# A change to a kernel

A Trainium2 kernel in raw Bass. Each change is traced through the code before it is run; then its result is given, and at the end why.

## The inputs

From the reference program:

~~~python
D_MODEL = 1024
BATCH = 1
SEQ = 256
DEPTH = 1
D_RNN = 1344
RNN_BLOCKS = 16
RNN_BLOCK_W = D_RNN // RNN_BLOCKS
RNN_CONV_W = 4
LRU_C = 8.0
N_HEADS = 16
N_KV = 4
HEAD_DIM = 64
GROUP = N_HEADS // N_KV
CMP_LEN = 32
CMP_STRIDE = 16
CMP_HIDDEN = 128
SEL_LEN = 64
N_SELECT = 16
WINDOW = 512
Q_BLOCK = 64
D_FF = 3 * D_MODEL
FFN_CONV_W = 3
EPS = 1e-6
NEG = -1e30
FORCE = 1e6
DEPTH_2 = 2
N_MIXERS = 4
N_HEADS_2 = D_MODEL // HEAD_DIM
ROPE_THETA = 10000.0
RMS_EPS = 1e-6
NEG_INF = -1e30
ATTN_QBLOCK = 128
MOBA_BLOCK = 256
MOBA_TOPK = 3
MOBA_QCHUNK = 32
MLA_HEADS = N_HEADS_2
MLA_Q_LORA = 3 * D_MODEL // 8
MLA_KV_LORA = D_MODEL // 4
MLA_NOPE = HEAD_DIM
MLA_ROPE = HEAD_DIM // 2
MLA_V = HEAD_DIM
DIL_GROUPS = ((128, 1), (512, 4), (2048, 16))
DIL_HEADS = N_HEADS_2
DIL_BLOCK = 128
SB_HEADS = N_HEADS_2
SB_QBLOCK = 128
D_FF_2 = ((8 * D_MODEL // 3 + 255) // 256) * 256
CONV_WIDTH = 3
_drawn_inputs = setup_inputs
def setup_inputs(seed=0):
    out = dict(first_inputs(seed))
    for name, value in second_inputs(seed + 1).items():
        if name != "x":
            out[name + "_2"] = value
    return out
def setup_inputs(seed=0):
    import zlib
    import numpy as np
    out = dict(_drawn_inputs(seed))
    spreads = {}
    factors = {'norm1_g': 5.21,
     'rg_b_a': 8.0,
     'rg_b_x': 8.0,
     'q_norm_g': 8.0,
     'k_cmp_norm_g': 8.0,
     'k_slc_norm_g': 8.0,
     'k_win_norm_g': 8.0,
     'cmp_pe_k': 8.0,
     'norm2_g': 3.007,
     'ffn_conv_b': 2.933,
     'norm_mix_2': 6.633,
     'norm_ffn_2': 3.029,
     'norm_final_2': 2.842,
     'b_q_norm_2': 8.0,
     'b_kv_norm_2': 8.0,
     'ffn_conv_b_2': 4.299}
    for name, (base, spread) in spreads.items():
        noise = np.random.default_rng([zlib.crc32(name.encode()), seed]).standard_normal(out[name].shape)
        drawn = base * np.exp(spread * noise) if base else spread * noise
        out[name] = jnp.asarray(drawn.astype(out[name].dtype))
    for name, factor in factors.items():
        out[name] = (out[name] * factor).astype(out[name].dtype)
    return out
~~~

## The kernel

This version passes the check below. Parts that the changes do not touch are left out, as marked.

~~~python
import collections
from contextlib import ExitStack
import numpy as np
import concourse.bass as bass
from concourse import mybir
F32 = mybir.dt.float32
F32R = mybir.dt.float32r
BF16 = mybir.dt.bfloat16
ALU = mybir.AluOpType
ACT = mybir.ActivationFunctionType
AX = mybir.AxisListType
P = 128
S = 256
TT = S // P
D = 1024
DT = D // P
D_RNN, RNN_BLOCKS = 1344, 16
BW = D_RNN // RNN_BLOCKS
RT = -(-D_RNN // P)
LRU_C = 8.0
NH, NKV, HD = 16, 4, 64
# ... lines 22 to 25 left out
QL, KVL, ROPE = 384, 256, 32
# ... lines 27 to 35 left out
LAG = 2
# ... lines 37 to 48 left out
def gate_blocks():
    out = []
    for m in range(RT):
        first = m - m % 2
        for gate in range(2):
            out += [(gate, m, k) for k in range(first, min(first + 2, RT))]
# ... lines 55 to 57 left out
STAGES = [("kvc", 4), ("rgate", RT), ("w1", 4), ("rx", RT), ("g", 1), ("lru", -(-len(GATES) // 8)), ("k", 4), ("q", 8),
          ("v", 4), ("yr", RT), ("mg", 16), ("ao", 8), ("wo", 8),
          ("ffn0", 3 * FFN_BLOCKS[0]),
          ("v1", 8), ("qk1", 16), ("wo1", 8), ("ffn1", 3 * FFN_BLOCKS[1]),
          ("c2", 6), ("uv", 2), ("ukq", 8), ("wo2", 8), ("ffn2", 3 * FFN_BLOCKS[2])]
BASE, N_CHUNKS = {}, 0
for _name, _n in STAGES:
    BASE[_name] = N_CHUNKS
    N_CHUNKS += _n
SIZE = dict(STAGES)
# ... lines 68 to 78 left out
SMALL = [("norm", 7 * DT), ("ones", 2), ("eps", 3), ("ident", 128), ("mask", 128), ("cmpmask", TT * NC), ("rowok", TT), ("blk2", 2),
# ... lines 80 to 90 left out
TILE_STAGES = [("kvc", 4, "dve"), ("rgate", RT, "dve"), ("rx", RT, "dve"), ("lru", 2 * RT, "act"),
               ("k", 4, "dve"), ("q", 8, "dve"), ("ao", 8, "dve"),
               ("c2", 6, "dve")]
TILE0, TILE_OWNER = {}, []
for _name, _n, _who in TILE_STAGES:
    TILE0[_name] = len(TILE_OWNER)
# ... lines 97 to 110 left out
def build(nc, weight_stream, small_in, x_in, out):
    with ExitStack() as ctx:
# ... lines 113 to 124 left out
        r_high = sb("r_high", [P, RT, S], F32R)
        r_low = sb("r_low", [P, RT, S], F32R)
# ... lines 127 to 131 left out
        bank = [ctx.enter_context(nc.psum_tensor(f"bank{i}", [P, 512], F32)) for i in range(8)]
        acc = bank[4:8]
        def par(name, a=0, n=None):
            at, size = AT[name]
            return small[:, at + a:at + (size if n is None else a + n)]
# ... lines 137 to 166 left out
        o0 = arena[:, 2048:4096].rearrange("p (t h d) -> p t h d", t=TT, h=NH)
# ... lines 168 to 177 left out
        o1 = arena[:, 8192:10240].rearrange("p (t h d) -> p t h d", t=TT, h=NH)
# ... lines 179 to 186 left out
        o2 = arena[:, 10240:12288].rearrange("p (t h d) -> p t h d", t=TT, h=NH)
# ... lines 188 to 223 left out
        chunk_used = sem("chunk_used")
# ... lines 225 to 245 left out
        r_high_ready = sem("r_high_ready")
# ... lines 247 to 286 left out
        o_turned = sem("o_turned")
# ... lines 288 to 328 left out
        def tile_read(eng, stage, i):
            who, n = TILE_OWNER[TILE0[stage] + i]
# ... lines 331 to 334 left out
        MG_LATE = {MG_AT[2 * j + 1] + 1: MG_EARLY + j for j in range(SIZE["mg"] - MG_EARLY)}
# ... lines 336 to 347 left out
        def product_done(eng, kind, i):
            last = units_of(kind, i)[-1]
            if last % 8 == 7:
                eng.wait_ge(chunk_used, BASE["ukq"] + last // 8 + 1)
# ... lines 352 to 354 left out
        def latent_splits():
            out, at = collections.defaultdict(list), -1
            for q in range(-SIZE["uv"], SIZE["ukq"]):
# ... lines 358 to 365 left out
        class Banks:
            def __init__(self, scores, turned, outputs, spare=None, spare_from=NH):
                self.scores, self.turned, self.outputs = scores, turned, outputs
                self.spare, self.spare_from = spare, spare_from
            def turned_bank(self, i):
                if self.spare is not None and i >= self.spare_from and (i - self.spare_from) % 2 == 0:
                    return bank[self.spare]
                return bank[self.turned[i % len(self.turned)]]
            def turned_free(self, i):
                ring = 2 if self.spare is not None and i >= self.spare_from else len(self.turned)
# ... lines 376 to 379 left out
        def of(banks, i):
            return bank[banks[i % len(banks)]]
# ... lines 382 to 385 left out
        def acc_bank_done(eng, n, p):
            if p < 3:
                eng.wait_ge(acc_done, 3 * (n - 1) + p + 1)
            else:
                eng.wait_ge(chunk_used, NORM_CHUNKS[n])
# ... lines 391 to 398 left out
        def lru_product_done(eng, t):
            if ends_lru_chunk(t):
                eng.wait_ge(chunk_used, BASE["lru"] + LRU_ENDS[t] // 8 + 1)
            else:
                eng.wait_ge(lru_done, sum(not ends_lru_chunk(n) for n in range(t + 1)))
        def lru_posts(split, post):
            q = 0
            for t, (gate, m, _) in enumerate(LRU_GROUPS):
                post(t, gate, m)
                while q < SIZE["lru"] and (LRU_ENDS[t] >= 8 * q + 7 or t == len(LRU_GROUPS) - 1):
# ... lines 409 to 454 left out
        def _(pe):
            mm = nc.tensor.matmul
            def split_product(out_ap, c, col, high, low, start, stop):
                wh = w_high[:, c % RING, col:col + P]
                wl = w_low[:, c % RING, col:col + P]
                mm(out_ap, wh, high, start=start, stop=False, skip_group_check=True)
                mm(out_ap, wh, low, start=False, stop=False, skip_group_check=True)
                return mm(out_ap, wl, high, start=False, stop=stop, skip_group_check=True)
            def moving_product(out_ap, c, col, n, high, low, start, stop):
                wh = w_high[:, c % RING, col:col + n]
                wl = w_low[:, c % RING, col:col + n]
                mm(out_ap, high, wh, start=start, stop=False, skip_group_check=True)
                mm(out_ap, high, wl, start=False, stop=False, skip_group_check=True)
                return mm(out_ap, low, wh, start=False, stop=stop, skip_group_check=True)
            def chunk_here(c, turn=0):
                pe.wait_ge(low_ready, turn + c + 1)
            def tile_bank(t):
                if t >= TILE_BANKS:
                    who, n = TILE_OWNER[t - TILE_BANKS]
                    pe.wait_ge(tile_free[who], n)
                return bank[t % TILE_BANKS]
            def two_tiles(first, second, c, n):
                chunk_here(c + 1)
                for k in range(DT):
                    if k % 2 == 0:
                        pe.wait_ge(h_low_ready, H_N[n] + k // 2 + 1)
                    for out_ap, at in ((first, c), (second, c + 1)):
# ... lines 482 to 493 stand in the diff
                    for k in range(DT):
                        if i == 0 and h_wait:
                            h_wait(k)
                        last = split_product(b[:, 0:S], c, k * P, high[:, k, :], low[:, k, :],
                                             k == 0, k == DT - 1)
                        if inside:
                            inside(i, k)
                    last.then_inc(chunk_used, 1)
                    if after:
                        after(i)
            def rows_of_bank(c, p, high, low, first, last):
                for m in (2 * p, 2 * p + 1):
                    ins = split_product(acc[p][:, (m % 2) * S:(m % 2 + 1) * S], c, m * P, high, low,
                                        first and m % 2 == 0, last)
                return ins
            def row_chunk(c, high, low, first=False, last=False):
# ... lines 510 to 521 stand in the diff
                        h_wait(k)
                for p in range(4):
                    for k in range(DT - LATE, DT):
                        ins = rows_of_bank(BASE[stage] + k, p, high[:, k, :], low[:, k, :], False, k == DT - 1)
                        if p == 3:
                            ins.then_inc(chunk_used, 1)
                    if p < 3:
                        ins.then_inc(acc_done, 1)
            def norm_sums(n):
                if n:
                    pe.wait_ge(acc_read, 4 * ACC_OF_NORM[n] + 4)
# ... lines 533 to 542 left out
            def attention(n, count, q, kpad, v, probs, probs_t, banks_free, before=None, between=None, use=ALL_BANKS, filled=0,
                          last=None):
                done = NH * n
                def scores(i):
                    if before:
                        before(i)
                    if i >= 3:
                        pe.wait_ge(probs_ready, done + i - 2)
# ... lines 551 to 556 left out
                def turn(i):
                    pe.wait_ge(probs_ready, done + i + 1)
                    if use.turned_free(i) > 0:
                        pe.wait_ge(probs_copied, done + use.turned_free(i))
# ... lines 561 to 564 left out
                def values(i):
                    pe.wait_ge(probs_copied, done + i + 1)
# ... lines 567 to 576 left out
                for i in range(count + 3):
                    if i < count:
# ... lines 579 to 585 left out
                    if 2 <= i < count + 2:
                        turn(i - 2)
                    if i >= filled:
                        if i == count + 2:
# ... lines 590 to 593 left out
                            between(i)
            def turn_output(n, o, pairs):
                flat = o.rearrange("p t h d -> p t (h d)")
                pe.wait_ge(probs_ready, NH * (n + 2))
                if 3 in pairs:
                    pe.wait_ge(probs_copied, NH * (n + 2))
                for p in pairs:
                    pe.wait_ge(o_read, 4 * (n + 1) + p + 1)
                    for m in (2 * p, 2 * p + 1):
                        for t in range(TT):
# ... lines 604 to 609 stand in the diff
                high, low = (r[:, :, :].rearrange("p k t -> p (k t)")[:, at:at + S]
                             for r, at in ((r_high, EVEN_HIGH), (r_low, EVEN_LOW)))
                for k in range(EVEN_PRODUCTS):
                    split_product(bank[3][:, 0:S], c, k * P, high, low, k == 0, k == EVEN_PRODUCTS - 1)
            def feed_forward(n, acc_use):
                base, s0, blocks = BASE[f"ffn{n}"], FFN_STEP0[n], FFN_BLOCKS[n]
                def gate_and_up(j, c, turn=0, more=0):
                    if j == 0:
                        two_tiles(bank[0][:, 0:S], bank[2][:, 0:S], c, 2 * n + 1)
                        norm_sums(2 * n + 1)
                        chunk_here(c + 2)
                        even_steps(c + 2)
                        return
                    for which, bank_read in enumerate((g_scaled, v_scaled)):
                        chunk_here(c + which, turn)
                        if j >= 2:
                            pe.wait_ge(bank_read, s0 + j - 2 + more + 1)
                        for k in range(DT):
                            last = split_product(bank[2 * which + j % 2][:, 0:S], c + which, k * P,
                                                 h_high[:, k, :], h_low[:, k, :], k == 0, k == DT - 1)
                        last.then_inc(chunk_used, 1)
                def hidden_of(j):
                    return r_high[:, j % SLOTS, :], r_low[:, j % SLOTS, :]
                def down(j, c, turn=0, more=0, first=False):
                    pe.wait_ge(hid_low, s0 + j + more + 1)
                    chunk_here(c, turn)
                    row_chunk(c, *hidden_of(j), first=first)
                def step(j, c, turn=0, more=0):
                    gate_and_up(j, c, turn, more)
                    down(j - LAG, c + 2, turn, more, first=j == LAG)
                gate_and_up(0, base)
                gate_and_up(1, base + 2)
                pe.wait_ge(std_ready, 2 * n + 2)
                step(2, base + 4)
                turns = (blocks - 3) // SLOTS
                with pe.Fori(0, turns) as i:
                    for q in range(SLOTS):
                        step(3 + q, base + 7 + 3 * q, 3 * SLOTS * i, SLOTS * i)
                for j in range(3 + SLOTS * turns, blocks):
                    step(j, base + 3 * j - 2)
                ends = [(blocks - LAG + q, base + 3 * blocks - LAG + q) for q in range(LAG)]
# ... lines 651 to 657 stand in the diff
                            ins.then_inc(chunk_used, 1)
                    if 0 in pair:
                        pe.wait_ge(hid_low, s0 + last + 1)
                        chunk_here(end)
                    for p in pair:
                        ins = rows_of_bank(end, p, *hidden_of(last), False, True)
                        ins.then_inc(acc_done if p < 3 else chunk_used, 1)
            pe.wait_ge(norm_loaded, 16)
            column_tiles("kvc", h_high, h_low,
                         lambda k: pe.wait_ge(h_low_ready, H_N[0] + k // 2 + 1) if k % 2 == 0 else None,
                         after=lambda i: norm_sums(0) if i == 1 else None)
            column_tiles("rgate", h_high, h_low)
            pe.wait_ge(small_loaded, 16)
            pe.wait_ge(r_low_ready, R_CMP + 1)
            flat_high, flat_low = (r[:, :, :].rearrange("p k t -> p (k t)") for r in (r_high, r_low))
            for j in range(CL // 2):
                c = BASE["w1"] + j // 4
                if j % 4 == 0:
                    chunk_here(c)
# ... lines 677 to 679 left out
                if j % 4 == 3:
                    ins.then_inc(chunk_used, 1)
# ... lines 682 to 693 left out
            column_tiles("rx", h_high, h_low, after=compression)
            c = BASE["g"]
            chunk_here(c)
# ... lines 697 to 701 left out
            ins.then_inc(chunk_used, 1)
            for t, (gate, m, blocks) in enumerate(LRU_GROUPS):
                b = tile_bank(TILE0["lru"] + t)
                pe.wait_ge(r_low_ready, R_CONV + blocks[-1][1] + 1)
                for n, (at, k) in enumerate(blocks):
                    c = BASE["lru"] + at // 8
                    if at % 8 == 0:
                        chunk_here(c)
                    ins = split_product(b[:, 0:S], c, at % 8 * P, r_high[:, k, :], r_low[:, k, :],
                                        n == 0, n == len(blocks) - 1)
                    if at % 8 == 7 or at == len(GATES) - 1:
                        ins.then_inc(chunk_used, 1)
# ... lines 714 to 727 left out
            column_tiles("k", h_high, h_low, after=lambda i: head_sums(i - 1) if i else None)
            column_tiles("q", h_high, h_low, after=lambda i: head_sums(i + 3))
            for i in range(4):
                c = BASE["v"] + i
                chunk_here(c)
# ... lines 733 to 736 left out
                ins.then_inc(chunk_used, 1)
# ... lines 738 to 756 left out
            for k in range(RT):
                c = BASE["yr"] + k
                chunk_here(c)
                pe.wait_ge(r_low_ready, R_SCAN + k + 1)
                for p in (0, 3, 1, 2):
                    if k == 0 and p in (1, 2):
                        pe.wait_ge(acc_read, 4 * ACC_V + 2 + p)
                    ins = rows_of_bank(c, p, r_high[:, k, :], r_low[:, k, :], k == 0, k == RT - 1)
                ins.then_inc(chunk_used, 1)
                for e in SPREADS.get(k, ()):
                    spread_roots(e)
            def merge_gates(i, halves=(0, 1)):
                c = BASE["mg"] + i
                if 0 in halves:
                    chunk_here(c)
# ... lines 772 to 774 left out
                for half in halves:
                    for k in range(4 * half, 4 * half + 4):
                        ins = split_product(b, c, k * P, h_high[:, k, :], h_low[:, k, :], k == 0, k == DT - 1)
                if 1 in halves:
                    ins.then_inc(chunk_used, 1)
# ... lines 780 to 805 left out
                    ins = mm(bank[3 + 2 * t + g // 2][:, (g % 2) * 256:(g % 2 + 1) * 256],
                             cmp_pt[:, 4 * t + g, :], cmp_v[:, g, :], start=True, stop=True)
                ins.then_inc(cmp_pv, 1)
            merge_gates(5)
            def merge_between(i):
                if i in MG_AT:
                    at = MG_AT.index(i)
                    merge_gates(MG_EARLY + at // 2, (at % 2,))
            pe.wait_ge(keys_spread, 4)
            attention(0, 2 * NH, lambda i, t: q0[:, i % NH // 2, t * P:(t + 1) * P],
                      lambda i: k0[:, i // NH, i % 2, i % NH // 4, :],
# ... lines 817 to 824 stand in the diff
            def values_all(stage, n_k, high, low, before=None, after=None, bank_read=None, inside=None):
                for k in range(n_k):
                    c = BASE[stage] + k
                    chunk_here(c)
                    if before:
                        before(k)
                    for t in range(TT):
                        for half in range(2):
                            if k == 0 and bank_read is not None:
                                pe.wait_ge(acc_read, 4 * bank_read + 2 * t + half + 1)
                            ins = moving_product(acc[2 * t + half][:, :], c, half * 512, 512,
                                                 high[:, k, t * P:(t + 1) * P], low[:, k, t * P:(t + 1) * P],
                                                 k == 0, k == n_k - 1)
                        if t == TT - 1:
                            ins.then_inc(chunk_used, 1)
                        if inside:
                            inside(k, t)
                    if after:
                        after(k)
            values_all("v1", DT, h_high, h_low, before=lambda k: pe.wait_ge(h_low_ready, H_N[2] + k // 2 + 1) if k % 2 == 0 else None,
                       after=lambda k: norm_sums(2) if k == 1 else None, bank_read=ACC_FFN0)
# ... lines 846 to 853 left out
            def query_or_key(n):
                c = BASE["qk1"] + n
                chunk_here(c)
                if n > QK_AHEAD:
                    pe.wait_ge(rope_in_ready, n)
                for k in range(DT):
                    ins = split_product(qk_bank(n), c, k * P, h_high[:, k, :], h_low[:, k, :], k == 0, k == DT - 1)
                ins.then_inc(chunk_used, 1)
            def next_query_or_key(i):
                n = i + QK_AHEAD
                if n <= SIZE["qk1"]:
                    turn_rope(n - 1)
                if n < SIZE["qk1"]:
                    query_or_key(n)
            query_or_key(0)
            for n in range(1, QK_AHEAD):
                query_or_key(n)
                turn_rope(n - 1)
            pe.wait_ge(zeros_ready, 2)
            attention(2, NH, lambda h, t: q1[:, h // 2, t * P:(t + 1) * P], lambda h: k1[:, h % 2, h // 2, :],
# ... lines 874 to 881 stand in the diff
                pe.wait_ge(c_sq_ready, 2 - which)
                for t in range(TT):
                    for e in range(first, last + 1):
                        ins = mm(latent_sums(which)[:, t:t + 1], c_sq[:, e, t * P:(t + 1) * P], ones,
                                 start=e == first, stop=e == last)
                ins.then_inc(c_sumsq, 1)
            def latent_root_spread(which):
                pe.wait_ge(c_rstd_ready, 2 - which)
                for t in range(TT):
                    ins = mm(latent_spread(which)[:, t * P:(t + 1) * P],
# ... lines 892 to 900 left out
            column_tiles("c2", h_high, h_low, inside=inside_latents, norm=4)
# ... lines 902 to 909 left out
            values_all("uv", 2, r_high[:, 3:5, :], r_low[:, 3:5, :], before=lambda k: pe.wait_ge(latent_low, k + 1),
                       inside=inside_values)
            def latent_product(kind, i, out_ap, h0, parts):
                for n in units_of(kind, i):
                    part = UNITS[n][2]
                    c = BASE["ukq"] + n // 8
                    if n % 8 == 0:
                        chunk_here(c)
                    ins = split_product(out_ap, c, n % 8 * P, r_high[:, h0 + part, :], r_low[:, h0 + part, :],
                                        part == 0, part == parts - 1)
                    if n % 8 == 7:
                        ins.then_inc(chunk_used, 1)
# ... lines 922 to 948 left out
                if i % 2 and i // 2 + 2 < DT:
                    key_product(i // 2 + 2)
                if i + QUERIES_AHEAD < NH:
                    query_product(i + QUERIES_AHEAD)
            for m in range(2):
                key_product(m)
            for h in range(QUERIES_AHEAD):
                query_product(h)
            attention(3, NH, lambda h, t: q2[:, h, t * P:(t + 1) * P], lambda h: k2[:, h, :],
                      lambda h, t: v2[:, t, h * HD:(h + 1) * HD], probs2, probs_t2,
# ... lines 959 to 966 stand in the diff
        def _(act):
            fn = nc.scalar.activation
            def split_high(c, i=None, steps=2):
                if c >= N_CHUNKS:
                    return
                turn, turn_dma = (0, 0) if i is None else (3 * steps * i, 16 * (3 * steps // RAW) * i)
                act.wait_ge(chunk_loaded[c % RAW], turn_dma + 16 * (c // RAW + 1))
                if c >= RING:
                    act.wait_ge(chunk_used, turn + c - RING + 1)
                fn(w_high[:, c % RING, :], w_raw[:, c % RAW, :], ACT.Copy).then_inc(high_ready, 1)
            def stage(name, post, count=None):
                for i in range(count or SIZE[name]):
                    c = BASE[name] + i
                    act.wait_ge(chunk_used, c + 1)
                    post(i)
                    split_high(c + RING)
            def stage_behind(name, post):
                for i in range(SIZE[name]):
# ... lines 985 to 987 left out
            def late_splits(end, count):
                for c in range(end - count, end):
                    split_high(c + RING)
            def tile(name, i):
                return bank[(TILE0[name] + i) % TILE_BANKS][:, 0:S]
# ... lines 993 to 996 left out
            def norm(n):
                for p in range(4):
# ... lines 999 to 1004 left out
                    if n < 6:
                        for k in (2 * p, 2 * p + 1):
                            ins = fn(h_high[:, k, :], x[:, k, :], ACT.Identity, scale=par("norm", n * DT + k, 1))
# ... lines 1008 to 1020 left out
            def attention(n, count, probs, between=None, use=ALL_BANKS):
                done = NH * n
                for i in range(count + 3):
                    if i < count:
                        act.wait_ge(max_ready, done + i + 1)
                        if i >= 3:
                            act.wait_ge(probs_turned, done + i - 2)
# ... lines 1028 to 1034 left out
            def output_high(n):
                for p in range(DT // 2):
                    act.wait_ge(o_turned, DT // 2 * n + p + 1)
                    fn(pieces(r_high, p).rearrange("p k t -> p (k t)"), bank[p][:, :], ACT.Copy).then_inc(r_high_ready, 1)
            def feed_forward(n):
# ... lines 1040 to 1044 left out
                def step(j, c, i=None):
                    turn, k = (0, 0) if i is None else (3 * SLOTS * i, SLOTS * i)
                    act.wait_ge(chunk_used, turn + c + 1)
                    if i is None and j == 0:
# ... lines 1049 to 1065 left out
                    fn(r_high[:, j % SLOTS, :], hidden[:, j % 2, :], ACT.Copy).then_inc(hid_high, 1)
# ... lines 1067 to 1081 left out
            norm(0)
# ... lines 1083 to 1102 left out
            def rgate(i):
                tile_read(act, "rgate", i)
                fn(gelu_gate[:, i, :], gelu_gate[:, i, :], ACT.Gelu_apprx_tanh)
                if i == 5:
                    act.wait_ge(windows_ready, 2)
                    fn(r_high[:, :, :].rearrange("p k t -> p (k t)")[:, 0:CL // 2 * WIN], windows,
# ... lines 1109 to 1115 left out
            stage("w1", hidden_cmp)
            def conv_high(i):
                act.wait_ge(conv_ready, i + 1)
                fn(r_high[:, i, :], conv[:, i, :], ACT.Copy).then_inc(r_high_ready, 1)
# ... lines 1120 to 1145 left out
            def branch_gates():
                act.wait_ge(chunk_used, BASE["g"] + 1)
# ... lines 1148 to 1179 left out
            def scan_high(m):
                act.wait_ge(gated_ready, m + 1)
                fn(r_high[:, m, :], i_gate[:, m, :], ACT.Copy).then_inc(r_high_ready, 1)
            for i in range(5):
                if i == 1:
                    act.wait_ge(chunk_used, BASE["v"] + SIZE["v"])
# ... lines 1186 to 1198 left out
            for i in range(1, RT - 1):
                c = BASE["yr"] + i
                act.wait_ge(chunk_used, c + 1)
# ... lines 1202 to 1204 left out
            act.wait_ge(chunk_used, BASE["yr"] + RT)
# ... lines 1206 to 1230 left out
            stage_behind("ao", merged)
            stage("wo", lambda i: None, DT - LATE)
            norm(1)
            late_splits(BASE["ffn0"], LATE)
            feed_forward(0)
            norm(2)
            late_splits(BASE["v1"], LAG)
            roots(2)
            stage("v1", lambda i: None, SIZE["v1"] - 1)
            act.wait_ge(chunk_used, BASE["v1"] + SIZE["v1"])
            for p in range(4):
                read_acc(p, v1[:, p // 2, (p % 2) * 512:(p % 2 + 1) * 512], scale=rstd_col[:, p // 2:p // 2 + 1])
            split_high(BASE["v1"] + SIZE["v1"] - 1 + RING)
            def rope_operand(n):
                act.wait_ge(chunk_used, BASE["qk1"] + n + 1)
# ... lines 1246 to 1252 left out
            attention(2, NH, probs1, lambda i: rope_operand(i + QK_AHEAD) if i + QK_AHEAD < SIZE["qk1"] else None,
                      BLOCK_BANKS)
            output_high(1)
            stage("wo1", lambda i: None, DT - LATE)
            norm(3)
            late_splits(BASE["ffn1"], LATE)
            feed_forward(1)
            norm(4)
# ... lines 1261 to 1269 left out
            def latents_high(a, b):
                for n in range(a, b):
                    act.wait_ge(c_normed, n + 1)
                    fn(r_high[:, LATENTS[n], :], c_norm[:, LATENTS[n], :], ACT.Copy).then_inc(latent_high, 1)
# ... lines 1274 to 1317 left out
            stage("wo2", lambda i: None, DT - LATE)
            norm(5)
            late_splits(BASE["ffn2"], LATE)
            feed_forward(2)
            norm(6)
            roots(6)
        @block.vector
        def _(dve):
# ... lines 1326 to 1333 left out
            def split_low(c, i=None):
                if c >= N_CHUNKS:
                    return
                dve.wait_ge(high_ready, (0 if i is None else 3 * SLOTS * i) + c + 1)
                v.tensor_tensor(w_low[:, c % RING, :], w_raw[:, c % RAW, :], f(w_high[:, c % RING, :]),
                                ALU.subtract).then_inc(low_ready, 1)
            def stage(name, post, wait=True, count=None, then=None):
                for i in range(count or SIZE[name]):
                    c = BASE[name] + i
                    if wait:
                        dve.wait_ge(chunk_used, c + 1)
# ... lines 1345 to 1348 left out
            def late_splits(end, count):
                for c in range(end - count, end):
                    split_low(c + RING)
            def tile(name, i):
                return bank[(TILE0[name] + i) % TILE_BANKS][:, 0:S]
            def low(dst, src, high, ready, n, done):
                dve.wait_ge(ready, n)
                v.tensor_tensor(dst, src, f(high), ALU.subtract).then_inc(done, 1)
            def norm(n):
                for p in range(5):
# ... lines 1359 to 1364 left out
                    if p and n < 6:
                        dve.wait_ge(h_high_ready, H_N[n] + p)
                        for k in (2 * p - 2, 2 * p - 1):
                            ins = v.scalar_tensor_tensor(h_low[:, k, :], x[:, k, :], par("norm", n * DT + k, 1),
# ... lines 1369 to 1372 left out
                for p, count in ((0, 2), (2, 4)):
                    dve.wait_ge(x_squared, 4 * n + count)
                    ins = v.tensor_tensor(pieces(squares, p), pieces(squares, p), pieces(squares, p + 1), ALU.add)
                    link(ins)
                v.tensor_tensor(pieces(squares, 0), pieces(squares, 0), pieces(squares, 2),
                                ALU.add).then_inc(squares_ready, 1)
            def inverse_roots(n):
                dve.wait_ge(std_ready, n + 1)
                if n in (0, 2):
                    v.reciprocal(rstd_col, std_col)
                v.reciprocal(rstd[:, :], rstd[:, :]).then_inc(rstd_ready, 1)
                dve.wait_ge(rstd_ready, n + 1)
            def scaled(dst, name, i):
# ... lines 1386 to 1392 stand in the diff
                    v.tensor_reduce(neg_max[:, h, 0:1], b[:, 0:P], AX.X, ALU.max, negate=True)
                    v.tensor_reduce(neg_max[:, h, 1:2], b[:, P:3 * P], AX.X, ALU.max, negate=True).then_inc(max_ready, 1)
                def copy_turned(i):
                    dve.wait_ge(probs_turned, done + i + 1)
                    if i >= 2:
                        dve.wait_ge(pv_done, done + i - 1)
                    v.tensor_copy(probs_t[:, i % 2, :], use.turned_bank(i)[:, 0:3 * P]).then_inc(probs_copied, 1)
                def output(g):
                    dve.wait_ge(pv_done, done + 4 * g + 4)
                    heads = slice(4 * g % NH, 4 * g % NH + 4)
                    w = weights_o[:, :, heads]
                    link(v.reciprocal(w, sums[:, :, heads]))
                    if gated:
# ... lines 1406 to 1409 left out
                    if gated:
                        if 4 * g >= NH:
                            dve.wait_ge(o_read, g - 3)
                        link(v.tensor_tensor(o_part, src, wide, ALU.mult))
                        v.tensor_tensor(dst, dst, o_part, ALU.add).then_inc(o_read, 1)
                    else:
                        v.tensor_tensor(dst, src, wide, ALU.mult).then_inc(o_read, 1)
                for i in range(count + 3):
                    if before:
                        before(i)
                    if 3 <= i <= filled:
                        copy_turned(i - 3)
                    if i < count:
# ... lines 1423 to 1434 stand in the diff
                base, s0, blocks, both = BASE[f"ffn{n}"], FFN_STEP0[n], FFN_BLOCKS[n], n == 0
                def tap(row, j):
                    at = AT[f"fcw{n}"][0] + row * blocks
                    return small[:, at + j:at + j + 1] if isinstance(j, int) else small[:, bass.ds(j + at, 1)]
                def back(dst, src, tokens, row, j):
                    return v.scalar_tensor_tensor(dst[:, tokens:S], src[:, 0:S - tokens], tap(row, j), dst[:, tokens:S],
                                                  ALU.mult, ALU.add)
                def hidden_low(j, k):
                    low(r_low[:, j % SLOTS, :], hidden[:, j % 2, :], r_high[:, j % SLOTS, :], hid_high,
                        k + (s0 + j + 1), hid_low)
                def step(j, c, i=None):
                    turn, k = (0, 0) if i is None else (3 * SLOTS * i, SLOTS * i)
                    count, slot, end = k + (s0 + j + 1), j % 2, j == blocks - 1
                    dve.wait_ge(chunk_used, turn + c + 1)
                    if i is None and j == 0:
# ... lines 1450 to 1455 left out
                    dve.wait_ge(tap_g, count)
                    back(taps_g[:, slot, :], scaled_g[:, slot, :], 1, 1, k + j).then_inc(tap_g2, 1)
                    dve.wait_ge(chunk_used, turn + c + 2)
                    v.tensor_tensor(scaled_v[:, slot, :], bank[2 + slot][:, 0:S], rstd[:, :],
                                    ALU.mult).then_inc(v_scaled, 1)
                    dve.wait_ge(tap_g2, count)
# ... lines 1462 to 1464 left out
                    if both:
                        dve.wait_ge(tap_v, count)
                        back(taps_v[:, slot, :], scaled_v[:, slot, :], 1, 4, k + j).then_inc(tap_v2, 1)
                        dve.wait_ge(tap_v2, count)
                        back(taps_v[:, slot, :], scaled_v[:, slot, :], 2, 3, k + j).then_inc(conv_v, 1)
                        dve.wait_ge(conv_v, count)
                    else:
                        dve.wait_ge(v_scaled, count)
                    value = (taps_v if both else scaled_v)[:, slot, :]
                    dve.wait_ge(gelu_ready, count)
# ... lines 1475 to 1492 left out
            norm(0)
# ... lines 1494 to 1500 left out
            stage("kvc", lambda i: scaled(kv_scaled[:, i, :], "kvc", i))
            def window(which, groups):
# ... lines 1503 to 1506 left out
                for g in groups:
                    pairs = kv2[:, 4 * which + g, :].rearrange("p (n j) -> p j n", j=2)[:, 0, :]
                    for half in range(2):
                        src = pairs[:, 8 * half:8 * half + 8 * NC].rearrange("p (c j) -> p j c", j=8)
# ... lines 1511 to 1514 left out
            def rgate(i):
                if 1 <= i <= 4:
                    window((i - 1) // 2, ((0, 1), (2, 3))[(i - 1) % 2])
                if i == 7:
                    flat = [r[:, :, :].rearrange("p k t -> p (k t)")[:, 0:CL // 2 * WIN] for r in (r_low, r_high)]
                    low(flat[0], windows, flat[1], r_high_ready, 1, r_low_ready)
            stage("rgate", lambda i: scaled(gelu_gate[:, i, :], "rgate", i), then=rgate)
# ... lines 1522 to 1539 left out
            stage("w1", lambda i: None, then=decay_rates)
            def conv_low(i):
                low(r_low[:, i, :], conv[:, i, :], r_high[:, i, :], r_high_ready, R_CONV + i + 1, r_low_ready)
# ... lines 1543 to 1563 left out
            stage("rx", rx_scale, then=rx)
# ... lines 1565 to 1600 left out
            stage("k", heads, then=lru_step)
            stage("q", lambda i: heads(4 + i), then=lambda i: lru_step(4 + i))
            dve.wait_ge(dve_step, grown[-1])
            driven, scanned = [], []
            for m in range(RT + 3):
# ... lines 1606 to 1621 left out
                if m >= 3:
                    low(r_low[:, m - 3, :], i_gate[:, m - 3, :], r_high[:, m - 3, :], r_high_ready,
# ... lines 1624 to 1651 left out
            def merge_scaled(i):
                dve.wait_ge(chunk_used, BASE["mg"] + i + 1)
# ... lines 1654 to 1682 left out
            for t in range(TT):
                dve.wait_ge(cmp_pv, t + 1)
                for half in range(2):
                    v.tensor_tensor(o0[:, t, 8 * half:8 * half + 8, :],
                                    bank[3 + 2 * t + half][:, :].rearrange("p (h d) -> p h d", h=8),
                                    weights_o[:, t, 8 * half:8 * half + 8].unsqueeze(2).to_broadcast([P, 8, HD]),
                                    ALU.mult).then_inc(cmp_done, 1)
            merge_scaled(5)
            split_low(BASE["mg"] + 5 + RING)
            dve.wait_ge(cmp_done, 4)
            def merge_gate(i):
                if i in MG_LATE:
                    merge_scaled(MG_LATE[i])
            def merge_split(i):
# ... lines 1697 to 1704 stand in the diff
            def merged(i):
                dve.wait_ge(merge_gated, 3 + i // 4)
                v.tensor_tensor(merge[:, 8 + i, :], merge[:, 8 + i, :], tile("ao", i), ALU.mult).then_inc(tile_free["dve"], 1)
                link(v.tensor_tensor(merge[:, i, :], merge[:, i, :], y_rnn[:, i, :], ALU.mult))
                v.tensor_tensor(y_rnn[:, i, :], merge[:, i, :], merge[:, 8 + i, :], ALU.add).then_inc(z_ready, 1)
                if i:
                    merge_low(i - 1)
            stage("ao", merged)
            merge_low(DT - 1)
            stage("wo", lambda i: None, count=DT - LATE)
            norm(1)
            late_splits(BASE["ffn0"], LATE)
            feed_forward(0)
            norm(2)
# ... lines 1719 to 1722 left out
            stage("v1", lambda i: None)
# ... lines 1724 to 1728 left out
                link(v.tensor_tensor(b, bank[7][:, 0:S], s64r, ALU.mult))
                if n % 2 == 0:
                    ins = v.tensor_tensor(q1[:, n // 2, :], a, b, ALU.add)
                else:
                    for j in range(2):
                        rows = slice(HD * j, HD * (j + 1))
                        ins = v.tensor_tensor(k1[rows, j, n // 2, :], a[rows, :], b[rows, :], ALU.add)
                ins.then_inc(rope_done, 1)
                split_low(BASE["qk1"] + n + RING)
            for n in range(QK_AHEAD - 1):
# ... lines 1739 to 1745 stand in the diff
            feed_forward(1)
            norm(4)
            late_splits(BASE["c2"], LAG)
            def latent_inverse(which):
                dve.wait_ge(c_std_ready, 2 - which)
                v.reciprocal(c_rstd[:, 2 * which:2 * which + 2],
                             c_std[:, 2 * which:2 * which + 2]).then_inc(c_rstd_ready, 1)
            def latents_normed(which, a, b):
                dve.wait_ge(c_spread, 2 - which)
                for n in range(a, b + 1):
# ... lines 1756 to 1759 left out
                    if n > a:
                        e = LATENTS[n - 1]
                        low(r_low[:, e, :], c_norm[:, e, :], r_high[:, e, :], latent_high, n, latent_low)
            def latents(i):
                if C2_ORDER[i] == 5:
                    scaled(c_raw[:, 5, :], "c2", i)
                else:
                    dve.wait_ge(chunk_used, BASE["c2"] + i + 1)
# ... lines 1768 to 1776 left out
            for i in range(SIZE["c2"]):
# ... lines 1778 to 1788 left out
            split_low(BASE["c2"] + SIZE["c2"] - 1 + RING)
            dve.wait_ge(chunk_used, BASE["uv"] + SIZE["uv"])
# ... lines 1791 to 1796 left out
            values_out(2)
            query_rope(0)
            query_rope(1)
            values_out(3)
            query_rope(2)
            def behind_maxima(i):
                if i < 2:
                    values_out(i)
                if i + QUERIES_AHEAD < NH:
                    query_rope(i + QUERIES_AHEAD)
                for c in LATENT_SPLITS[i - 1]:
# ... lines 1808 to 1814 stand in the diff
            feed_forward(2)
            norm(6)
            inverse_roots(6)
            for k in range(DT):
                ins = v.scalar_tensor_tensor(x_norm[:, k, :], x[:, k, :], par("norm", 6 * DT + k, 1), rstd[:, :],
                                             ALU.mult, ALU.mult)
                if k % 2:
                    ins.then_inc(norm_ready, 1)
def column_chunks(w, width=P):
    k, n = w.shape
    padded = np.zeros((k, -(-n // width) * width), w.dtype)
# ... lines 1826 to 1847 left out
def lay_out_weights(a):
# ... lines 1849 to 1869 left out
    parts = {
# ... lines 1871 to 1877 left out
        "ao": column_chunks(a["w_attn_out"]), "wo": row_chunks(a["w_out"]),
# ... lines 1879 to 1881 left out
        "wo1": row_chunks(a["a_w_o_2"][0]),
# ... lines 1883 to 1889 left out
        "uv": row_chunks(uv), "wo2": row_chunks(a["b_w_o_2"][0]),
# ... lines 1891 to 1899 left out
def lay_out_small(a):
# ... lines 1901 to 1921 left out
    turned = np.cos(angles(ROPE))
    turned[HD + ROPE:] = np.sin(angles(ROPE))[HD + ROPE:]
    turned[HD + ROPE:HD + ROPE + half] *= -1.0
    put("cs32", turned)
# ... lines 1926 to 1933 left out
    put("norm", np.concatenate([feature_tiles(g) for g in norms], 1))
# ... lines 1935 to 1966 left out
~~~

## The check

Each version is built for the chip and then run in the instruction-level simulator with its race detector on. The run must end, and the outputs must be finite and agree with the reference within bounds. A version can fail by a data race, a semaphore race, a deadlock, NaN or inf, wrong values, a read of memory that it has not written, or a refusal by the build. The simulator fills memory that was never written with NaN and refuses most reads of bytes that still belong to an earlier tile.

## Change 1, to the kernel above

~~~diff
--- before.py
+++ after.py
@@ -482,12 +482,12 @@
                         ins = split_product(out_ap, at, k * P, h_high[:, k, :], h_low[:, k, :], k == 0, k == DT - 1)
                         if k == DT - 1:
                             ins.then_inc(chunk_used, 1)
-            def column_tiles(stage, high, low, h_wait=None, after=None, inside=None, norm=None):
+            def column_tiles(stage, high, low, h_wait=None, after=None, inside=None, norm=None, first=0):
                 if norm is not None:
                     banks = [tile_bank(TILE0[stage] + i)[:, 0:S] for i in range(2)]
                     two_tiles(*banks, BASE[stage], norm)
                     norm_sums(norm)
-                for i in range(0 if norm is None else 2, SIZE[stage]):
+                for i in range(first if norm is None else 2, SIZE[stage]):
                     c = BASE[stage] + i
                     chunk_here(c)
                     b = tile_bank(TILE0[stage] + i)
@@ -510,12 +510,21 @@
                 for p in range(4):
                     ins = rows_of_bank(c, p, high, low, first, last)
                 ins.then_inc(chunk_used, 1)
-            def output_projection(stage, high, low, h_wait=None):
+            def output_projection(stage, high, low, h_wait=None, free=(), inside=None):
                 for k in range(DT - LATE):
                     chunk_here(BASE[stage] + k)
                     if h_wait:
                         h_wait(k)
-                    row_chunk(BASE[stage] + k, high[:, k, :], low[:, k, :], first=k == 0)
+                    if k == 0 and inside:
+                        for p in free:
+                            rows_of_bank(BASE[stage], p, high[:, 0, :], low[:, 0, :], True, False)
+                        inside()
+                        for p in range(4):
+                            if p not in free:
+                                ins = rows_of_bank(BASE[stage], p, high[:, 0, :], low[:, 0, :], True, False)
+                        ins.then_inc(chunk_used, 1)
+                    else:
+                        row_chunk(BASE[stage] + k, high[:, k, :], low[:, k, :], first=k == 0)
                 chunk_here(BASE[stage] + DT - 1)
                 for k in range(DT - LATE, DT):
                     if h_wait:
@@ -604,6 +613,21 @@
                             at = (m % 2) * S + t * P
                             ins = nc.tensor.transpose(bank[p][:, at:at + P], flat[:, t, m * P:(m + 1) * P], ident)
                     ins.then_inc(o_turned, 1)
+            def output_tiles():
+                first = BASE["ao"]
+                chunk_here(first + 1)
+                banks = [tile_bank(TILE0["ao"] + i)[:, 0:S] for i in range(2)]
+                for i, some in ((0, range(2)), (0, range(2, 6)), (1, range(6)), (0, (6, 7)), (1, (6, 7))):
+                    for k in some:
+                        if i == 0:
+                            turned(0)(k)
+                        ins = split_product(banks[i], first + i, k * P, r_high[:, k, :], r_low[:, k, :],
+                                            k == 0, k == DT - 1)
+                        if k == DT - 1:
+                            ins.then_inc(chunk_used, 1)
+                    if some == range(2):
+                        turn_output(0, o0, (3,))
+                column_tiles("ao", r_high, r_low, first=2)
             def turned(n):
                 return lambda k: pe.wait_ge(r_low_ready, R_O[n] + k // 2 + 1) if k % 2 == 0 else None
             def even_steps(c):
@@ -651,7 +675,7 @@
                 (_, before), (last, end) = ends
                 pe.wait_ge(hid_low, s0 + last)
                 chunk_here(before)
-                for pair in ((0, 1), (2,), (3,)):
+                for pair in ((0, 1, 2), (3,)):
                     for p in pair:
                         ins = rows_of_bank(before, p, *hidden_of(last - 1), False, False)
                         if p == 3:
@@ -817,8 +841,7 @@
                       lambda i, t: v0[:, i // NH, t, (i % NH // 4) * HD:(i % NH // 4 + 1) * HD], probs0, probs_t0,
                       lambda: pe.wait_ge(cmp_done, 4), between=merge_between,
                       last=lambda: turn_output(0, o0, range(3)))
-            turn_output(0, o0, (3,))
-            column_tiles("ao", r_high, r_low, turned(0))
+            output_tiles()
             pe.wait_ge(mg_scaled, 16)
             output_projection("wo", h_high, h_low, lambda k: pe.wait_ge(h_low_ready, H_Z + k + 1))
             feed_forward(0, ACC_FFN0)
@@ -874,8 +897,7 @@
                       lambda h, t: v1[:, t, h * HD:(h + 1) * HD], probs1, probs_t1, lambda: None,
                       lambda h: pe.wait_ge(rope_done, max(2 * (h // 2) + 2, h + 1)), next_query_or_key, BLOCK_BANKS,
                       last=lambda: turn_output(1, o1, range(3)))
-            turn_output(1, o1, (3,))
-            output_projection("wo1", r_high, r_low, turned(1))
+            output_projection("wo1", r_high, r_low, turned(1), free=(0, 2, 3), inside=lambda: turn_output(1, o1, (3,)))
             feed_forward(1, ACC_FFN1)
             def latent_norm_sums(which):
                 first, last = ((0, 2), (3, 4))[which]
@@ -959,8 +981,7 @@
                       lambda: pe.wait_ge(acc_read, 4 * ACC_V2 + 4),
                       queries_and_keys, next_products, LATENT_BANKS, filled=NH - QUERIES_AHEAD,
                       last=lambda: turn_output(2, o2, range(3)))
-            turn_output(2, o2, (3,))
-            output_projection("wo2", r_high, r_low, turned(2))
+            output_projection("wo2", r_high, r_low, turned(2), free=(0, 2, 3), inside=lambda: turn_output(2, o2, (3,)))
             feed_forward(2, ACC_FFN2)
             norm_sums(6)
         @block.scalar
@@ -1386,7 +1407,7 @@
                 dve.wait_ge(chunk_used, BASE[name] + i + 1)
                 v.tensor_tensor(dst, tile(name, i), rstd[:, :], ALU.mult).then_inc(tile_free["dve"], 1)
             def attention(n, count, o, probs_t, gated=False, before=None, after=None, use=ALL_BANKS, filled=0):
-                done = NH * n
+                done, ends = NH * n, 0 if gated else n - 1
                 def row_max(i):
                     dve.wait_ge(scores_ready, done + i + 1)
                     b, h = of(use.scores, i), i % NH
@@ -1423,12 +1444,14 @@
                         row_max(i)
                     if max(2, filled) <= i < count + 2:
                         copy_turned(i - 2)
+                    if i == count + 2:
+                        output_low(ends, (0,))
                     if i >= 3 and i % 4 == 2:
                         output((i - 3) // 4)
                     if after:
                         after(i)
-            def output_low(n):
-                for p in range(DT // 2):
+            def output_low(n, pairs):
+                for p in pairs:
                     low(pieces(r_low, p), bank[p][:, :].rearrange("p (k t) -> p k t", k=2), pieces(r_high, p),
                         r_high_ready, R_O[n] + p + 1, r_low_ready)
             def feed_forward(n):
@@ -1697,8 +1720,8 @@
                 if i - 1 in MG_LATE:
                     split_low(BASE["mg"] + MG_LATE[i - 1] + RING)
             attention(0, 2 * NH, o0, probs_t0, gated=True, before=merge_gate, after=merge_split)
+            output_low(0, (1, 2, 3))
             merge_gate(2 * NH + 3)
-            output_low(0)
             merge_split(2 * NH + 4)
             def merge_low(i):
                 low(h_low[:, i, :], y_rnn[:, i, :], h_high[:, i, :], h_high_ready, H_Z + i + 1, h_low_ready)
@@ -1739,7 +1762,7 @@
                 rope(n)
             attention(2, NH, o1, probs_t1,
                       after=lambda i: rope(i + QK_AHEAD - 1) if i + QK_AHEAD <= SIZE["qk1"] else None, use=BLOCK_BANKS)
-            output_low(1)
+            output_low(1, (1, 2, 3))
             stage("wo1", lambda i: None, count=DT - LATE)
             norm(3)
             late_splits(BASE["ffn1"], LATE)
@@ -1808,7 +1831,7 @@
                     split_low(c)
             attention(3, NH, o2, probs_t2, after=behind_maxima, use=LATENT_BANKS,
                       filled=NH - QUERIES_AHEAD)
-            output_low(2)
+            output_low(2, (1, 2, 3))
             stage("wo2", lambda i: None, count=DT - LATE)
             norm(5)
             late_splits(BASE["ffn2"], LATE)
~~~

### Trace

1. The hunks, in order.
- `column_tiles` gains `first=0`, the start of the tile loop.
- `output_projection` gains `free` and `inside`. Chunk 0 may go to some `acc` banks, then `inside()`, then to the other banks.
- New `output_tiles`: ao tiles 0 and 1 interleaved around `turn_output(0, o0, (3,))`. It touches their tile banks, bank 3, `o_turned` and `chunk_used`.
- The `feed_forward` tail: pairs `(0,1),(2,),(3,)` become `(0,1,2),(3,)`, over banks 4 to 7, `acc_done` and `chunk_used`.
- Three call sites on PE: ao, wo1 and wo2. The last two use `free=(0, 2, 3)`.
- DVE `attention`: `ends`, and `output_low(ends, (0,))` at `i == count + 2`, before the last `output`. It touches `r_low` slots of pair 0, `r_high_ready` and `r_low_ready`.
- `output_low` takes `pairs`. The three later calls pass `(1, 2, 3)`, and for n=0 the call now precedes `merge_gate(2 * NH + 3)`.

2. `ends`. Attention 0 is gated, so `ends` is 0; attention 2 gives 1; attention 3 gives 2. These match the later `output_low(0/1/2, (1, 2, 3))`. Each layer raises `r_low_ready` four times in order p=0,1,2,3, against `R_O[n] + p + 1`. `output_low` is defined after `attention` but before any call. The counts hold.

3. Can the DVE block at the last trip? For count=32 the trip is i=34. `copy_turned(31)` ran at i=33, since `i < count + 2`. `output(6)` ran at i=30 and gave `o_read` 7. The trip waits `r_high_ready` for pair 0, which ACT raises after `o_turned` 1. PE raises that in `last=lambda: turn_output(0, o0, range(3))`, whose waits are `probs_ready` 32 and `o_read` 5, 6 and 7. None needs DVE trip 34. `output(7)` then waits `pv_done` 32, and the values need `probs_copied` 32, already given. For count=16 the trip is i=18: `output(2)` ran at i=14, so `o_read` is 11 for n=1 (4·2+3), again what pairs 0 to 2 need. No cycle through these lines.

4. ACT between its attention 0 and `output_high(0)` is left out. If ACT waited there for the sixteenth merge scaling, `output_low` would stand before `merge_scaled(15)` and close a cycle. The printed `merged` waits `merge_gated` only in stage ao. Nothing printed puts such a wait ahead of `output_high`, so this stays open.

5. Pair 3 for n=0. PE now does `chunk_here(first + 1)` and the k=0,1 products before turning pair 3. The products need `R_O[0] + 1`, given at DVE trip 34 before `output(7)`. The turn needs `o_read` 8, from `output(7)`. `output_low` pair 3 then follows. Does the weight wait depend on a later DVE line? Chunk ao+1 is mg+17, split once with mg chunk 17-RING. Only the last late gate (15) is split at `merge_split(2 * NH + 4)`, which follows `output_low`; that would matter only for RING=2. For RING of 3 or more the responsible gate is 14 or lower. Its key cannot be 34, as no `merge_split(35)` exists, so it is split by trip 34, behind at most `output_low(ends, (0,))` and `output(7)`. RING's value is left out; the run-ahead the code uses suggests more than two.

6. `output_tiles` loop. (0, k 0-1) waits pair 0; `some == range(2)` is true, so pair 3 is turned. (0, k 2-5) waits pairs 1 and 2. (1, k 0-5) has no wait of its own, but pairs 0 to 2 are already observed. (0, 6-7) waits pair 3, and (1, 6-7) follows. A tuple never equals `range(2)`, and the second entry is `range(2, 6)`, so the turn occurs once. k=7 raises `chunk_used` for chunk 0, then chunk 1, matching stage order. `first=2` continues with all pairs read.

7. Banks there. TILE0["ao"] is 4+11+11+22+4+8 = 60. With 4 (or 3) tile banks, tiles 0 and 1 sit in banks 0 and 1. `start` on bank 0 comes after `r_low_ready` for pair 0, which follows both the ACT copy and the DVE subtract. Bank 1 is started after the pair 2 wait, hence after its own readers. The two open groups are in different banks, and the Trainium skill limits a `first_mm` clear to one 2 KiB bank, so neither loses its bits. The transposes go to bank 3. TILE_BANKS is left out; `acc = bank[4:8]` fits 4.

8. `merge_scaled(15)` now runs after `output_low`. Whose bank could be overwritten early? `last` turned into banks 0 to 2, and bank 3 is turned after `o_read` 8, which never covered this read. So the gate's bank can only be among 4 to 7, and the next writer there is wo, behind `pe.wait_ge(mg_scaled, 16)`. Closed for tiles in banks 0 to 3.

9. wo1 and wo2 chunk 0. Order: `chunk_here`, `h_wait(0)` (pair 0), banks 4, 6 and 7, then the turn of pair 3 (waits `o_read` of the last output), then bank 5. The last DVE read in flight is `output(3)`, from an outputs bank. If it is bank 5, the `o_read` wait inside `turn_output` covers it. The outputs lists are left out; if `output(3)` read bank 4, 6 or 7, it would race. The omission of 1 from `free` points at bank 5. Among the other readers, `output(2)` precedes `o_read` 11; rope's bank 7 precedes `rope_done`; `copy_turned(15)` precedes DVE trip 18; score readers precede `probs_ready`. All are observed.

10. Groups and weights. Each bank receives `first=True` on its even m only, once. `ins` after the second loop is the bank 5 product; per the Trainium skill matmuls complete in program order, so its `chunk_used` covers the whole chunk. wo1's chunk 0 is qk1+16, split in `rope` before the last trip. wo2's comes from `LATENT_SPLITS`, not fully printed, but its splits do not depend on the projection.

11. `r_low` pair 0 is written earlier. Readers were the latent products or yr. DVE waits `r_high_ready`, behind `o_turned` from a later PE transpose, so those reads are complete.

12. `feed_forward` tail. In pair (0,1,2) the `before` rows go to three banks, then `0 in pair` waits for `last` and its chunk, and each end row raises `acc_done`. Pair (3,) raises `chunk_used` for both chunks. Order and totals are unchanged.

13. Weighing. The riskiest new access is the write of banks 4, 6 and 7 before `output(3)` has finished; it closes if that output is in bank 5, protected by `pe.wait_ge(o_read, 4 * (n + 1) + p + 1)`. The hidden ACT order before `output_high(0)` is the second risk, a deadlock. Neither is shown to fail, and the printed waits fit a working reorder. The forecast is a pass.

Verdict before the run: it passes the check (chance of passing: 79 in 100).

### Result

The version passed the check. It also gave the right result on a Trainium2 chip.

## Why change 1 passed

A near version failed with a data race:

~~~text
PsumBankConflict: PSUM bank conflict (core 0): PE WRITE(bank1) and the earlier Activation READ(bank1) both use PSUM bank 1, partitions 0-31, and nothing orders them: the earlier instruction is Activation instruction #327 and engine PE is only synchronized with Activation instructions through #326.
Prior Instruction I-8206 : ACT Activation wait:S[o_turned]>=2 out=[dt.float32r@r_high_set+512:[[2816, 128], [1, 512]]] in=[dt.float32@bank1_set:[[512, 128], [1, 512]], 0, 1, 0] func=ActivationFunctionType.Copy  update:S[r_high_ready]++1
[cut]
~~~

From that version to this one:

~~~diff
--- before.py
+++ after.py
@@ -618,13 +618,14 @@
                 chunk_here(first + 1)
                 banks = [tile_bank(TILE0["ao"] + i)[:, 0:S] for i in range(2)]
-                for k in range(DT):
-                    turned(0)(k)
-                    if k == 2:
-                        turn_output(0, o0, (3,))
-                    for i in range(2):
+                for i, some in ((0, range(2)), (0, range(2, 6)), (1, range(6)), (0, (6, 7)), (1, (6, 7))):
+                    for k in some:
+                        if i == 0:
+                            turned(0)(k)
                         ins = split_product(banks[i], first + i, k * P, r_high[:, k, :], r_low[:, k, :],
                                             k == 0, k == DT - 1)
                         if k == DT - 1:
                             ins.then_inc(chunk_used, 1)
+                    if some == range(2):
+                        turn_output(0, o0, (3,))
                 column_tiles("ao", r_high, r_low, first=2)
             def turned(n):
@@ -1720,6 +1721,6 @@
                     split_low(BASE["mg"] + MG_LATE[i - 1] + RING)
             attention(0, 2 * NH, o0, probs_t0, gated=True, before=merge_gate, after=merge_split)
+            output_low(0, (1, 2, 3))
             merge_gate(2 * NH + 3)
-            output_low(0, (1, 2, 3))
             merge_split(2 * NH + 4)
             def merge_low(i):
~~~

The closest danger is the first product of ao tile 1, which overwrites `bank[1]`. ACT's `output_high` still reads that bank for pair 1, and so does DVE's `output_low`. In the passing version, tile 1 starts only after `(0, range(2, 6))`. There `turned(0)(k)` at k=2 waits for `R_O[0] + 2`, which DVE's pair 1 subtract raises after its own read of bank 1 and after the `r_high_ready` that ACT's copy raises.

The near version looped `for i in range(2)` inside `for k in range(DT)`. At k=0 tile 1 was written to bank 1 after the wait for `R_O[0] + 1` alone, which is pair 0. The message names the pair: `PE WRITE(bank1)` against the ACT Copy with `wait:S[o_turned]>=2`, instruction #327, with PE synchronized only through #326. That #326 is the pair 0 copy is likely; it is not printed.

The deciding rule is in the message and in the Trainium skill's PSUM page: two engines may not use the same bank and 32-partition quadrant unordered, reads included. The skill says the chip reports an error and can drop or corrupt data. The near version was not run on the chip as far as shown.

The trace in hindsight. The forecast was right. Step 7 decided it: "Bank 1 is started after the pair 2 wait, hence after its own readers". Step 6 supplies the order, with k 2-5 of tile 0 taking pairs 1 and 2 before tile 1 begins. Step 11's list of readers is incomplete: before wo1 the last printed readers of `r_low` pair 0 are the `hidden_of` products of `feed_forward(0, ACC_FFN0)`, not the latent products or yr. They are earlier PE products too, so its argument through `o_turned` still holds. Recounted: TILE0["ao"] is 60, `o_read` is 7 before DVE trip 34, and 11 at the matching point of n=1.

Steps 4, 5, 7, 8 and 9 rested partly on left-out lines: ACT's order before `output_high(0)`, RING, TILE_BANKS, the late gate's bank and the outputs banks. The pass settles for the simulator that no deadlock and no conflict on the acc banks arises there, though it does not print those values. The near message confirms that ao tile 1 uses bank 1.

To carry over. When output tiles are interleaved to start earlier, check for each tile's own PSUM bank that a wait before its first write covers the last reads of that bank on both ACT and DVE; a wait for the operand of the first product may cover a different bank.
